# A change to a kernel

A Trainium2 kernel in raw Bass. Each change is traced through the code before it is run; then its result is given, and at the end why.

## The inputs

From the reference program:

~~~python
D_MODEL = 1024
BATCH = 1
SEQ = 512
DEPTH = 2
RMS_EPS = 1e-6
L2_EPS = 1e-6
CHUNK = 64
CONV_K = 4
GDN_HEADS = 4
GDN_DK = 128
GDN_DV = 128
HGRN_HEADS = 4
HGRN_DK = 128
HGRN_DV = 128
RET_HEADS = 4
RET_DK = D_MODEL // RET_HEADS
RET_DV = 2 * RET_DK
ROPE_BASE = 10000.0
N_GROUPS = 4
EXPERTS_PER_GROUP = 4
N_EXPERTS = N_GROUPS * EXPERTS_PER_GROUP
D_EXPERT = 256
TOP_K_INNER = 2
N_EVEN = (DEPTH + 1) // 2
N_ODD = DEPTH // 2
GDN_QK_W = GDN_HEADS * GDN_DK
GDN_V_W = GDN_HEADS * GDN_DV
GDN_CONV_W = 2 * GDN_QK_W + GDN_V_W
HGRN_K_W = HGRN_HEADS * HGRN_DK
HGRN_V_W = HGRN_HEADS * HGRN_DV
EVEN_SPLITS = (GDN_CONV_W, GDN_V_W, GDN_HEADS, GDN_HEADS, HGRN_K_W, HGRN_K_W, HGRN_V_W, HGRN_V_W)
EVEN_IN = sum(EVEN_SPLITS)
EVEN_MIX_W = GDN_V_W + HGRN_V_W
RET_QK_W = RET_HEADS * RET_DK
RET_V_W = RET_HEADS * RET_DV
ODD_SPLITS = (RET_QK_W, RET_QK_W, RET_V_W, RET_V_W)
ODD_IN = sum(ODD_SPLITS)
ODD_MIX_W = RET_V_W
kernel_name = 'hybrid_gdn_hgrn2_retnet_hmoe'
def setup_inputs(seed: int = 0) -> dict:
    key = jax.random.key(seed)
    ks = jax.random.split(key, 24)
    f32 = jnp.float32
    def normal(k, shape, scale):
        return scale * jax.random.normal(k, shape, f32)
    def gain(k, shape):
        return 1.0 + 0.02 * jax.random.normal(k, shape, f32)
    dt = jnp.exp(jax.random.uniform(ks[6], (N_EVEN, GDN_HEADS), f32, math.log(1e-3), math.log(1e-1)))
    return {
        'x': normal(ks[0], (BATCH, SEQ, D_MODEL), 1.0),
        'norm_mix_w': gain(ks[1], (DEPTH, D_MODEL)),
        'norm_ffn_w': gain(ks[2], (DEPTH, D_MODEL)),
        'even_w_in': normal(ks[3], (N_EVEN, D_MODEL, EVEN_IN), D_MODEL ** -0.5),
        'gdn_conv_w': normal(ks[4], (N_EVEN, CONV_K, GDN_CONV_W), CONV_K ** -0.5),
        'gdn_a_log': jnp.log(jax.random.uniform(ks[5], (N_EVEN, GDN_HEADS), f32, 1.0, 16.0)),
        'gdn_dt_bias': dt + jnp.log(-jnp.expm1(-dt)),
        'gdn_norm_w': gain(ks[7], (N_EVEN, GDN_DV)),
        'hgrn_lb_logits': normal(ks[8], (DEPTH + 1, HGRN_K_W), 0.1),
        'hgrn_norm_w': gain(ks[9], (N_EVEN, HGRN_DV)),
        'even_w_out': normal(ks[10], (N_EVEN, EVEN_MIX_W, D_MODEL), EVEN_MIX_W ** -0.5),
        'odd_w_in': normal(ks[11], (N_ODD, D_MODEL, ODD_IN), D_MODEL ** -0.5),
        'ret_norm_w': gain(ks[12], (N_ODD, RET_DV)),
        'odd_w_out': normal(ks[13], (N_ODD, ODD_MIX_W, D_MODEL), ODD_MIX_W ** -0.5),
        'router_c_w': normal(ks[14], (DEPTH, D_MODEL, N_GROUPS), D_MODEL ** -0.5),
        'router_c_b': normal(ks[15], (DEPTH, N_GROUPS), 0.01),
        'router_f_w': normal(ks[16], (DEPTH, D_MODEL, N_EXPERTS), D_MODEL ** -0.5),
        'router_f_b': normal(ks[17], (DEPTH, N_EXPERTS), 0.01),
        'moe_w_gate_up': normal(ks[18], (DEPTH, N_EXPERTS, D_MODEL, 2 * D_EXPERT), D_MODEL ** -0.5),
        'moe_w_down': normal(ks[19], (DEPTH, N_EXPERTS, D_EXPERT, D_MODEL), D_EXPERT ** -0.5),
        'final_norm_w': gain(ks[20], (D_MODEL,)),
    }
def setup_inputs(seed=0):
    import zlib
    import numpy as np
    out = dict(_drawn_inputs(seed))
    spreads = {}
    factors = {'hgrn_lb_logits': 8.0,
     'ret_norm_w': 4.38,
     'router_c_b': 4.778,
     'router_f_b': 4.415,
     'final_norm_w': 2.957}
    for name, (base, spread) in spreads.items():
        noise = np.random.default_rng([zlib.crc32(name.encode()), seed]).standard_normal(out[name].shape)
        drawn = base * np.exp(spread * noise) if base else spread * noise
        out[name] = jnp.asarray(drawn.astype(out[name].dtype))
    for name, factor in factors.items():
        out[name] = (out[name] * factor).astype(out[name].dtype)
    return out
~~~

## The kernel

This version passes the check below. Parts that the changes do not touch are left out, as marked.

~~~python
from contextlib import ExitStack
import concourse.bass as bass
from concourse import mybir
import numpy as np
F32 = mybir.dt.float32
F32R = mybir.dt.float32r
I32 = mybir.dt.int32
I8 = mybir.dt.int8
U32 = mybir.dt.uint32
ALU = mybir.AluOpType
ACT = mybir.ActivationFunctionType
AX = mybir.AxisListType
P = 128
# ... lines 14 to 31 left out
SLOT_TILES = NE + 7
# ... lines 33 to 48 left out
def ahead_of_rows(db, t):
    i = first_piece(db)
    return {0: [i + 3] if db != MOE_AT[0] else [], NT - 1: [i + 4, i + 5, i + 6]}.get(t, [])
# ... lines 52 to 86 left out
    for T in range(NT):
# ... lines 88 to 115 left out
    for T in range(NT + 1):
# ... lines 117 to 147 left out
        for T in range(NT):
# ... lines 149 to 177 left out
        T = step[1]
# ... lines 179 to 184 left out
        for T in Ts:
# ... lines 186 to 191 left out
        for T in Ts:
            out += [(("X", 3, T), "dve"), (("XT", 3, T), "dve")]
        for T in Ts:
            out += [(("B", T), "act"), (("BT", T), "act")]
        for T in Ts:
            out += [(("B2", T), "act")]
        for T in Ts:
            out += [(("N2", T), "dve")]
        for T in Ts:
            out += [(("IT", T), "act")]
        for T in Ts:
# ... lines 203 to 228 left out
def build(nc, a, out):
    ctx = ExitStack()
    with ctx:
        def sb(name, shape, dt=F32):
            return ctx.enter_context(nc.sbuf_tensor(name, shape, dt))
        def sem(name):
            return ctx.enter_context(nc.semaphore(name))
# ... lines 236 to 253 left out
        S = sb("state", [P, 512])
# ... lines 255 to 258 left out
        ar = sb("arena", [P, 22528])
# ... lines 260 to 262 left out
        ps = ctx.enter_context(nc.psum_tensor("ps", [P, 8, 512], F32))
        def reg(off, n):
            return ar[:, off:off + n]
        def v3(ap, k):
            return ap.rearrange("p (k n) -> p k n", k=k)
# ... lines 268 to 340 left out
        def s_(name):
            if name not in SEM:
                SEM[name] = sem(name)
            return SEM[name]
# ... lines 345 to 355 left out
                if MOE_PIECE[l] <= i < MOE_PIECE[l] + 6 * NE:
                    q = i - MOE_PIECE[l]
                    if q < 4:
                        return gate_up_src(l, 0, q)
                    if q >= 6 * NE - 2:
                        return down_src(l, NE - 1, q - (6 * NE - 2))
                    return moe_src(l, 0, *divmod(q - 4, 6))
            db = i // 4 if i < MOE_PIECE[0] else (i - 6 * NE) // 4
            kp = (i - first_piece(db)) % 4
            kind, which, c = BLOCKS[db]
            if kind.endswith("in"):
                w = a["even_w_in"][0] if kind == "even_in" else a["odd_w_in"][0]
                return w.rearrange("(p k) c -> p k c", k=KD)[:, 2 * kp:2 * kp + 2, c:c + 512]
            w = a["even_w_out"][0] if kind == "even_out" else a["odd_w_out"][0][DM * which:DM * which + DM]
            return w.rearrange("(k p) c -> p k c", p=P)[:, 2 * kp:2 * kp + 2, c:c + 512]
        def gate_up_src(l, e, j):
            w = a["moe_w_gate_up"][l].rearrange("e (p k) c -> p e k c", k=KD)
            return w[:, bass.ds(e, 1), 2 * j:2 * j + 2, :].squeeze(1) if not isinstance(e, int) else w[:, e, 2 * j:2 * j + 2, :]
        def down_src(l, e, hf):
            w = a["moe_w_down"][l].rearrange("e (k p) c -> p e k c", p=P)
            c = 512 * hf
            return w[:, bass.ds(e, 1), :, c:c + 512].squeeze(1) if not isinstance(e, int) else w[:, e, :, c:c + 512]
        def moe_src(l, e, par, q):
            return gate_up_src(l, e + (par + 1), q) if q < 4 else down_src(l, e + par, q - 4)
        def wait_lo(eng, i):
            eng.wait_ge(lo_dve if lo_by_dve(i) else lo_pool, lo_count(i))
        def wait_used(eng, i):
            db = i // 4 if i < MOE_PIECE[0] else (i - 6 * NE) // 4
            kp = i - first_piece(db)
            assert 0 <= kp < 4
            if kp == 3:
                eng.wait_ge(dense_ready, 4 * db + 4)
            else:
                eng.wait_ge(piece_used, 3 * db + kp + 1)
        def wait_spl_free(eng, i):
            j = i - NSPL
            for l, m in enumerate(MOE_PIECE):
                if m <= j < m + 6 * NE:
                    eng.wait_ge(s_("moe_used"), 6 * NE * l + j - m + 1)
                    return
            if j >= 0:
                wait_used(eng, j)
        def tile(name):
            return ps[:, 4 + SIDE_AT[name] % 4, :]
        def tile_is_ready(eng, name):
            eng.wait_ge(tile_ready, SIDE_AT[name] + 1)
        def tile_is_read(eng, name):
            eng.wait_ge(tile_read[SIDE[SIDE_AT[name]][1]], SIDE_READ[name])
        def hT_hi_count(name):
# ... lines 405 to 420 stand in the diff
                self.reads += 1
                self(ins, tile_read[self.who])
        def bc_h(ap, n=P):
            return ap.unsqueeze(2).broadcast_to([ap.shape[0], 4, n])
        def bc_m(ap, n=4):
            return ap.unsqueeze(1).broadcast_to([ap.shape[0], n, ap.shape[1]])
        def cols(T, w=P):
            return slice(T * w, T * w + w)
        def mm3(dst, lh, ll, rh, rl, first, last):
            nc.tensor.matmul(dst, lh, rh, start=first, stop=False)
            nc.tensor.matmul(dst, lh, rl, start=False, stop=False)
            return nc.tensor.matmul(dst, ll, rh, start=False, stop=last)
        NORM_W = [a["norm_mix_w"][0], a["norm_ffn_w"][0], a["norm_mix_w"][1], a["norm_ffn_w"][1], a["final_norm_w"]]
        def x_ready(n, T):
            if n == 0:
                return s_(f"x_loaded{T}"), 16
            if n in (1, 3):
                return dense_read["dve"], evac_count({1: 9, 3: 25}[n], T)
            return s_(f"moe_added{n // 2 - 1}"), T + 1
        RO = 12288
        Lst = reg(RO, 128)
        ones = reg(RO + 128, 128)
        lg = v3(reg(RO + 256, 80), 4)
        g0 = reg(RO + 356, 4)
        r_a = v3(reg(RO + 384, 16), 4)
        r_b = v3(reg(RO + 400, 16), 4)
        gm = v3(reg(RO + 416, 16), 4)
        r_c = reg(RO + 432, 64).rearrange("p (T g e) -> p T g e", T=4, g=4)
        fs = v3(reg(RO + 496, 16), 4)
        m1 = v3(reg(RO + 512, 16), 4)
        m2 = v3(reg(RO + 528, 16), 4)
        mx = reg(RO + 544, 4)
        mx2 = reg(RO + 548, 4)
        gp = reg(RO + 552, 4)
        ed = reg(RO + 556, 4)
        oh = [v3(reg(RO + 560 + 64 * n, 64), 4) for n in range(2)]
        anyh = v3(reg(RO + 3344, 64), 4)
        any80 = reg(RO + 3344, 80)
        ahead = v3(reg(RO + 3424, 64), 4)
        ahead80 = reg(RO + 3424, 80)
        slotv = v3(reg(RO + 752, 64), 4)
        tmp64 = v3(reg(RO + 816, 64), 4)
        ncnt = reg(RO + 880, 16)
        ovc = reg(RO + 896, 16)
        ovi = reg(RO + 912, 16)
        ovt = reg(RO + 928, 16)
        slotf = reg(RO + 944, 8)
        slots_u = reg(RO + 952, 8).bitcast(U32)
        tokv = reg(RO + 960, 8)
        first4 = reg(RO + 968, 4)
        hotB = v3(reg(RO + 1440, 1024), 8)
        hotA = v3(reg(RO + 2464, 8 * SLOT_TILES), 8)
        iotas = reg(RO + 2656, 24 + SLOT_TILES + P)
        iota8, offs16 = iotas[:, 0:8], iotas[:, 8:24]
        iotaA, iotaB = iotas[:, 24:24 + SLOT_TILES], iotas[:, 24 + SLOT_TILES:24 + SLOT_TILES + P]
        lgT = ar[0:20, RO + 2832:RO + 2832 + SEQ]
        slotA = reg(RO + 3520, 8)
        slotB = reg(RO + 3528, 8)
        sA_i, sB_i = reg(RO + 3536, 8).bitcast(U32), reg(RO + 3544, 8).bitcast(U32)
        lgb = ar[0:20, RO + 3552:RO + 3553]
        eidf = reg(RO + 996, 8)
        cmp7 = reg(RO + 1004, 112)
        rw = v3(reg(RO + 1120, 160), 8)
        w12 = small[:, 404:412]
        onesrow = reg(RO + 1408, 16)
        zero16 = reg(RO + 1424, 16)
        def overflow_flag(eng, l):
            eng.wait_ge(s_("slots_known"), l + 1)
            return eng.value_load(eid[0:1, 7:8], min_val=0, max_val=7)
        def overflow_sp(sp, l):
            n = overflow_flag(sp, l)
            with sp.If(n > 0):
                with sp.Fori(0, 7) as j:
                    sp.wait_ge(s_(f"ov_stored{l}"), j + 1)
                    settle(sp)
                    e = sp.value_load(eid[0:1, bass.ds(j, 1)], min_val=0, max_val=NE - 1)
                    wg = a["moe_w_gate_up"][l].rearrange("e (p k) c -> p e (k c)", k=KD)[:, bass.ds(e, 1), :].squeeze(1)
                    wd = a["moe_w_down"][l].rearrange("e (k p) c -> p e k c", p=P)[:, bass.ds(e, 1), :, :].squeeze(1)
                    sp.dma_start(ovWg.rearrange("p k c -> p (k c)"), wg).then_inc(s_(f"ov_w{l}"), 16)
                    sp.dma_start(ovWd, wd).then_inc(s_(f"ov_w{l}"), 16)
        def settle(eng):
            eng.wait_ge(hi_done, 1)
        gate_cell = sb("gate_cell", [P, 1])
        block = ctx.enter_context(nc.Block())
        @block.sync
        def _(sp):
            def load_x(T):
                sp.dma_start(X[:, T, :], a["x"][0].rearrange("(T p) d -> T p d", p=P)[T]).then_inc(s_(f"x_loaded{T}"), 16)
            load_x(0)
            sp.dma_start(ident[:, :], a["c_ident"]).then_inc(s_("ident_loaded"), 16)
            sp.dma_start(wb(0), NORM_W[0].rearrange("(a n) -> a n", a=1).broadcast_to([P, DM])).then_inc(s_("wb0_loaded"), 16)
            for T in range(1, NT):
                load_x(T)
            small_ones = [(U[:, :], a["c_U"]), (m16[:, :], a["c_m16"]), (moff[:, :], a["c_moff"]),
                  (lv_raw, a["c_lv"]), (resetm[:, :], a["c_reset"]),
                  (raw_vec[0:48, :], a["gdn_conv_w"][0].rearrange("j (g p) -> (j g) p", p=P)),
                  (raw_vec[48:60, :], a["hgrn_lb_logits"].rearrange("r (h p) -> (r h) p", p=P)),
                  (dtb, a["gdn_dt_bias"].broadcast_to([P, 4])), (alog, a["gdn_a_log"].broadcast_to([P, 4])),
                  (gnw[:, :], a["gdn_norm_w"].broadcast_to([P, P])), (hnw[:, :], a["hgrn_norm_w"].broadcast_to([P, P])),
# ... lines 520 to 526 stand in the diff
                    wait_lo(sp, before)
                if RAW_SLOTS[i] == NRAW and i < MOE_PIECE[1] + NRAW_MOE:
                    for l, m in enumerate(MOE_PIECE):
                        if i == m + NRAW:
                            sp.wait_ge(dense_ready, 4 * (MOE_AT[l] - 1))
                sp.dma_start(raw_at(i), piece_src(i)).then_inc(raw_loaded[RAW_SLOTS[i]], 16)
            def moe_loads(l):
                m = MOE_PIECE[l]
                for i in range(m, m + 16):
                    load(i)
                with sp.Fori(1, NE // 2 - 1) as it:
                    for j in range(12):
                        n = m + 4 + j
                        sp.wait_ge(lo_dve, it * 12 + (lo_count(n) - 12))
                        sp.dma_start(raw_at(n), moe_src(l, it * 2, j // 6, j % 6)).then_inc(raw_loaded[RAW_SLOTS[n]], 16)
                for i in range(m + 88, m + 6 * NE):
                    load(i)
            for i in range(MOE_PIECE[0]):
                load(i)
            moe_loads(0)
            after = MOE_PIECE[0] + 6 * NE
            for i in range(after, after + 4):
                load(i)
            overflow_sp(sp, 0)
            sp.wait_ge(s_("yp_loaded3"), 16)
            for i in range(after + 4, MOE_PIECE[1]):
                load(i)
            moe_loads(1)
            for i in range(MOE_PIECE[1] + 6 * NE, NPIECE):
                load(i)
            overflow_sp(sp, 1)
            for T in range(NT):
                sp.wait_ge(s_("h_ready"), 4 * 4 + T + 1)
                sp.dma_start(out[0].rearrange("(T p) d -> T p d", p=P)[T], htok(4)[:, T % 2, :]).then_inc(s_(f"out_stored{T % 2}"), 16)
            sp.wait_ge(s_("out_stored0"), 32)
            sp.wait_ge(s_("out_stored1"), 32)
        @block.gpsimd
        def _(pool):
            L = Line(pool, "pool")
            def lo(i):
                if i >= NPIECE or lo_by_dve(i):
                    return
                pool.wait_ge(hi_done, i + 1)
                wait_spl_free(pool, i)
                pool.tensor_tensor(wl[:, i % NSPL, :, :], raw_at(i), wh[:, i % NSPL, :, :].bitcast(F32),
                                   ALU.subtract).then_inc(lo_pool, 1)
            def first_lo(n):
                if n == 0:
                    for i in range(3):
                        lo(i)
# ... lines 577 to 666 left out
            pool.memset(mhalf, -0.5).then_inc(L.own, 1)
            L.n[L.own.name] = 1
            pool.wait_ge(L.own, 1)
            for _ in range(2):
                pool.nop().then_inc(s_("ysb_free"), 1)
            for step in SCHEDULE:
# ... lines 673 to 689 left out
                elif step[0] == "l2":
                    pool.wait_ge(s_("l2_r"), 8)
                    for T in range(NT):
                        k = v3(KT[:, T, :], 4)
                        pool.tensor_tensor(k, k, bc_h(rn[:, 16 + 4 * T:20 + 4 * T]), ALU.mult).then_inc(s_("k_normed"), 1)
# ... lines 695 to 706 left out
        def _(act):
# ... lines 708 to 715 left out
            def dense_tile(db, t):
                act.wait_ge(dense_ready, 4 * db + t + 1)
                return ps[:, t, :]
            def consts():
                act.wait_ge(s_("consts_loaded"), 16 * 12)
# ... lines 721 to 752 left out
            def load_wb(n):
                act.dma_start(wb(n), NORM_W[n].rearrange("(a n) -> a n", a=1).broadcast_to([P, DM])).then_inc(s_("wb_loaded"), 16)
# ... lines 755 to 799 left out
            def gdn_inverse(pr):
                Ts = (2 * pr, 2 * pr + 1)
                def copy(name, dst, after=None):
                    tile_is_ready(act, name)
                    if after is not None:
# ... lines 805 to 836 left out
            def hgrn(step):
                n = {"hdiag": 0, "hlevel": step[1] + 1 if len(step) > 1 else 0}.get(step[0])
                if n is not None:
# ... lines 840 to 917 left out
            def moe(l):
# ... lines 919 to 924 left out
                def silu(E, par, count):
                    act.wait_ge(used, count)
                    act.activation(sg[:, par, :], ps[:, par, 0:FE], ACT.Silu).then_inc(s_("silu_done"), 1)
# ... lines 928 to 934 left out
                def expert(it, par):
# ... lines 936 to 944 left out
                    act.activation(HTH[:, 4 + par, 0:256], ps[:, 6, 0:256], ACT.Copy).then_inc(s_("aT_hi"), 1)
# ... lines 946 to 955 left out
                    for hf in range(2):
                        act.wait_ge(used, it * 12 + (6 * NE * l + 6 * par + 4 + n0 + hf + 1))
                        act.activation(ysb[:, par, 512 * hf:512 * hf + 512], ps[:, 2 + hf, :], ACT.Copy).then_inc(s_("y_read"), 1)
# ... lines 959 to 968 left out
                with act.If(n > 0):
                    with act.Fori(0, 7) as j:
                        for g in range(2):
                            act.wait_ge(s_(f"ov_xT{l}"), j * 2 + (g + 1))
                            act.activation(hTf[:, 4 * g:4 * g + 4, 0:P], v3(ps[:, 4 + g, :], 4), ACT.Copy).then_inc(s_(f"ov_xTr{l}"), 1)
                        act.wait_ge(s_(f"ov_gu{l}"), j + 1)
                        act.activation(sg[:, 0, :], ps[:, 0, 0:FE], ACT.Silu).then_inc(s_(f"ov_silu{l}"), 1)
                        act.wait_ge(s_(f"ov_aT{l}"), j + 1)
                        act.activation(hTf[:, 0:2, P:2 * P], ps[:, 6, 0:256].rearrange("p (k n) -> p k n", k=2), ACT.Copy).then_inc(s_(f"ov_aTr{l}"), 1)
                        for hf in range(2):
                            act.wait_ge(s_(f"ov_yp{l}"), j * 2 + (hf + 1))
                            act.activation(ysb[:, 0, 512 * hf:512 * hf + 512], ps[:, 2 + hf, :], ACT.Copy).then_inc(s_(f"ov_y{l}"), 1)
# ... lines 981 to 984 left out
            def xT_hi(l, e, par):
                for g in range(2):
                    act.wait_ge(s_("xT_ready"), e * 2 + (32 * l + g + 1))
                    act.activation(HTH[:, 2 * par + g, :], ps[:, 4 + g, :], ACT.Copy).then_inc(s_("xT_hi"), 1)
            for _ in range(2):
                act.nop().then_inc(s_("y_read"), 1)
            for step in SCHEDULE:
# ... lines 992 to 994 left out
                elif k == "norm":
                    norm(step[1])
                    if step[1] == 2:
                        for n, (dst, src) in enumerate(((cos_t, a["c_cos"]), (sin_t, a["c_sin"]), (rnw, a["ret_norm_w"].broadcast_to([P, RDV])))):
# ... lines 999 to 1005 left out
                    pass
                elif k == "gates":
                    gates_act()
                elif k == "tok":
                    tok(step[1], step[2])
                elif k == "l2":
                    l2()
                elif k == "gdn_decay":
                    gdn_decay(step[1])
                elif k == "gdn_x1":
                    gdn_x1(step[1])
                elif k == "gdn_inverse":
                    gdn_inverse(step[1])
                elif k == "fcum":
                    fcum(step[1])
                elif k == "evac_gate":
                    evac(step[1], (step[2],))
                elif k == "scan":
                    scan_out("so", step[1], 0)
                elif k == "hscan":
                    scan_out("ho", step[1], 512)
                elif k == "onorm":
                    onorm(*step[1:])
                elif k in ("hdiag", "hlevel", "hstate"):
                    hgrn(step)
                elif k == "evac":
                    if step[1] in (8, 24):
                        l = int(step[1] == 24)
                        load_wb(2 * l + 1)
                        for dst, src in ((Lst, a["c_Lst"]), (iotas, a["c_iota"]),
                                         (lgb[0:4, :], a["router_c_b"][l].rearrange("(a n) -> a n", n=1)),
                                         (lgb[4:20, :], a["router_f_b"][l].rearrange("(a n) -> a n", n=1)),
                                         (rw[:, :, 0:4], a["router_c_w"][l].rearrange("(p k) c -> p k c", k=KD)),
                                         (rw[:, :, 4:20], a["router_f_w"][l].rearrange("(p k) c -> p k c", k=KD)),
                                         (tokv, a["c_tok"]), (first4, a["c_first"])):
                            act.dma_start(dst, src).then_inc(s_("router_loaded"), 16)
                    if evac_engine(step[1]) == "act":
                        evac(step[1])
                elif k == "yT":
                    yT(*step[1:])
                elif k == "score":
                    h = step[1]
                    if h > 0:
                        act.wait_ge(tile_read["dve"], SIDE_READ[("sc", h - 1, NT - 1)])
                    act.dma_start(DH, a["c_decay"][h]).then_inc(s_("dh_loaded"), 16)
                elif k == "ro":
                    ro(step[1])
                elif k == "moe":
                    hi(MOE_PIECE[step[1]] + 3)
                    moe(step[1])
# ... lines 1056 to 1061 stand in the diff
                tile_is_ready(dve, "vec")
                D.read(dve.tensor_copy(vec[:, :], tile("vec")[:, 0:60]), "vec")
                D(dve.tensor_copy(lvmask[:, :, :], lv_raw))
                lb3 = vec[:, 48:60]
                D(tt(lbs[:, 0:4], lb3[:, 0:4], lb3[:, 4:8], ALU.max))
                D(tt(lbs[:, 0:4], lbs[:, 0:4], lb3[:, 8:12], ALU.max))
                D(tt(v3(lbt[:, 0:12], 3), v3(lb3, 3), bc_m(lbs[:, 0:4], 3), ALU.subtract), s_("lb_args"))
                dve.wait_ge(s_("lb_exp"), 1)
                D(tt(lbs[:, 4:8], lbt[:, 0:4], lbt[:, 4:8], ALU.add))
                D(tt(lbs[:, 4:8], lbs[:, 4:8], lbt[:, 8:12], ALU.add))
                D(dve.reciprocal(lbs[:, 4:8], lbs[:, 4:8]))
                D(tt(lbs[:, 8:12], lbt[:, 0:4], lbs[:, 4:8], ALU.mult))
                D(ts(c1, lbs[:, 8:12], -0.5, 0.5, ALU.mult, ALU.add))
                D(tt(c2, lbs[:, 8:12], c1, ALU.add))
                dve.wait_ge(s_("wba_hi"), 1)
                D(tt(wba_l[:, :, :], wba_raw, wba_h[:, :, :].bitcast(F32), ALU.subtract), s_("wba_lo"))
            def combine(l, T):
                dve.wait_ge(s_(f"yp_loaded{T}"), 16 * (l + 1))
                D(stt(X[:, T, :], YP[:, T, 0, :], w12[:, 2 * T:2 * T + 1], X[:, T, :], ALU.mult, ALU.add))
                D(stt(X[:, T, :], YP[:, T, 1, :], w12[:, 2 * T + 1:2 * T + 2], X[:, T, :], ALU.mult, ALU.add), s_(f"moe_added{l}"))
            def norm(n):
                moe_l = n // 2 - 1 if n in (2, 4) else None
                if moe_l is not None:
                    combine(moe_l, 0)
                    combine(moe_l, 1)
                if n == 0:
                    dve.wait_ge(s_("wb0_loaded"), 16)
                else:
                    dve.wait_ge(s_("wb_loaded"), 16 * n)
                for T in range(NT):
                    if T >= 2:
                        if n < 4:
                            tile_is_ready(dve, ("hT", n, T - 2, 1))
                        if n in (1, 3):
                            dve.wait_ge(s_(f"h_stored{T % 2}"), 32 * (n // 2) + 16)
                        if n == 4:
                            dve.wait_ge(s_(f"out_stored{T % 2}"), 16)
                    dve.wait_ge(s_("norm_r"), 4 * n + T + 1)
                    D(stt(htok(n)[:, T % 2, :], X[:, T, :], rs[:, T:T + 1], wb(n), ALU.mult, ALU.mult), s_("h_ready"))
                    if moe_l is not None and T + 2 < NT:
                        combine(moe_l, T + 2)
                    if n in (0, 2) and T >= 1:
                        lo_tiles(("hT", n, T - 1), T - 1)
                if n in (0, 2):
                    lo_tiles(("hT", n, 3), 3)
            def lo_tiles(name, T):
                for g in range(2):
                    nm = name + (g,)
                    dve.wait_ge(s_("hT_hi_made"), hT_hi_count(nm))
                    D.read(tt(HTL[:, 4 * g:4 * g + 4, cols(T)], v3(tile(nm), 4), HTH[:, 4 * g:4 * g + 4, cols(T)].bitcast(F32),
                              ALU.subtract), nm)
            def gate_inputs():
# ... lines 1114 to 1116 left out
                D(ts(spt, zsp, -1.0, None, ALU.mult))
                D(tt(esp, zsp, spt, ALU.max))
                D(dve.tensor_copy(v3(beta, 4), ba[:, :, 0:4]), s_("z_ready"))
            def gates():
                dve.wait_ge(s_("gate_exp"), 3)
                D(ts(spt, esp, 1.0, None, ALU.add), s_("sp_ready"))
                D(ts(beta, beta, 0.5, 0.5, ALU.mult, ALU.add))
# ... lines 1124 to 1136 left out
            def l2():
                for T in range(NT):
                    dve.wait_ge(s_("l2_r"), T + 1)
                    D(tt(v3(Y0[:, T, 0:512], 4), v3(Y0[:, T, 0:512], 4), bc_h(rn[:, 4 * T:4 * T + 4]), ALU.mult), s_("q_normed"))
            def gdn_decay(T):
# ... lines 1142 to 1145 left out
                D(tt(v3(PA[1][:, q, :], 4), v3(gb, 4), bc_h(gc[:, h4]), ALU.subtract))
                D(ts(PA[0][:, q, :], PA[1][:, q, :], 0.0, None, ALU.max))
                D(ts(PA[1][:, q, :], PA[1][:, q, :], 0.0, None, ALU.min), s_("g_args"))
# ... lines 1149 to 1151 left out
                D(tt(v3(PA[0][:, q, :], 4), v3(PA[0][:, q, :], 4), bc_h(beta[:, h4]), ALU.mult))
# ... lines 1153 to 1164 left out
            def gdn_x1(T):
# ... lines 1166 to 1169 left out
                D(tt(v3(PA[9][:, q, :], 4), v3(VT[:, T, :], 4), bc_h(beta[:, h4]), ALU.mult))
                D(tt(v3(PA[10][:, q, :], 4), v3(KT[:, T, :], 4), bc_h(bege[:, h4]), ALU.mult))
                D(tt(v3(KT[:, T, :], 4), v3(KT[:, T, :], 4), bc_h(kde[:, h4]), ALU.mult), s_("vk_ready"))
# ... lines 1173 to 1186 left out
            def scan(c):
# ... lines 1188 to 1191 left out
                D(tt(v3(Stmp[:, :], 4), v3(S[:, :], 4), bc_h(egl[:, c, :]), ALU.mult))
# ... lines 1193 to 1196 left out
            def onorm(w, Ts):
# ... lines 1198 to 1201 left out
                D(ts(oss[:, a_:b_], oss[:, a_:b_], 1.0 / DK, EPS, ALU.mult, ALU.add), s_("o_ms"))
            def oscale(w, Ts):
                dve.wait_ge(s_("o_r"), onorm_count(w, Ts))
                for T in Ts:
                    y = v3(Y0[:, T, 512 * w:512 * w + 512], 4)
                    D(tt(y, y, bc_h(ors[:, 4 * T:4 * T + 4]), ALU.mult))
# ... lines 1208 to 1212 left out
            def level_args(n):
                if n == len(LEVELS):
                    b = halves(HBf, CH // 2)
                    D(tt(halves(LE, CH // 2), b[:, :, CH - 1:CH].broadcast_to([P, 2048 // CH, CH]), b, ALU.subtract), s_("lv_args"))
# ... lines 1217 to 1219 left out
                ref = b[:, :, s - 1:s].broadcast_to([P, 2048 // (2 * s), s])
# ... lines 1221 to 1244 left out
            def hscan(c):
                D(tt(v3(Stmp[:, :], 4), v3(S[:, :], 4), bc_h(v3(LE, 4)[:, :, CH * c + CH - 1]), ALU.mult))
# ... lines 1247 to 1253 left out
            def evac(db, ts_=tuple(range(4))):
# ... lines 1255 to 1266 left out
                elif which == "hf":
                    for t in range(4):
                        dense_read_by_act(db, t)
                        D(ts(HB[:, t, :], HK[:, t, :], c1[:, t:t + 1], c2[:, t:t + 1], ALU.mult, ALU.add), s_("f_ready"))
                        D(ts(HK[:, t, :], HB[:, t, :], -1.0, 1.0, ALU.mult, ALU.add))
                elif which in ("z", "hg"):
                    wgt = gnw if which == "z" else hnw
                    w = int(which == "hg")
                    for t in ts_:
                        dense_read_by_act(db, t)
                        z = zt[:, t % 2, :]
                        y = Y0[:, t, 512 * w:512 * w + 512]
                        D(tt(v3(z, 4), v3(z, 4), bc_m(wgt[:, :]), ALU.mult))
                        D(tt(y, y, z, ALU.mult), s_("z_used"))
                elif kind == "odd_in" and which[0] in ("rq", "rk"):
                    dst = RQ if which[0] == "rq" else RK
                    dve.wait_ge(s_("ret_consts"), 48)
                    for hh in range(2):
                        dense_read_by_act(db, 2 * hh + 1)
                        D(tt(dst[:, hh, 0, :], rtmp[:, 0, :], cos_t, ALU.mult))
                        D(tt(rprod, rtmp[:, 1, :], sin_t, ALU.mult))
                        D(tt(dst[:, hh, 0, :], dst[:, hh, 0, :], rprod, ALU.subtract))
                        D(tt(dst[:, hh, 1, :], rtmp[:, 0, :], sin_t, ALU.mult))
                        D(tt(rprod, rtmp[:, 1, :], cos_t, ALU.mult), s_("rot_done"))
                        D(tt(dst[:, hh, 1, :], dst[:, hh, 1, :], rprod, ALU.add), s_("rot_ready"))
                elif kind == "odd_in" and which[0] == "rg":
                    h = which[1]
                    dve.wait_ge(s_("ro_r"), h + 1)
                    for t in range(4):
                        dense_read_by_act(db, t)
                        y = Y1[:, t, h * RDV:(h + 1) * RDV]
                        D(stt(y, y, ors[:, t:t + 1], gt[:, t % 2, :], ALU.mult, ALU.mult))
                        D(tt(y, y, rnw, ALU.mult), s_("g_used"))
                elif kind.endswith("out"):
                    for t in range(4):
                        dve.wait_ge(dense_ready, 4 * db + t + 1)
                        x = X[:, t, c0:c0 + 512]
                        D(tt(x, x, ps[:, t, :], ALU.add), dense_read["dve"])
            def score(h):
                dve.wait_ge(s_("dh_loaded"), 16 * (h + 1))
                if h > 0:
                    tile_is_ready(dve, ("ro", h - 1, NT - 1))
                for J in range(NT):
                    n = SEQ - P * J
                    tile_is_ready(dve, ("sc", h, J))
                    D.read(tt(RAT[:, J, 0:n], tile(("sc", h, J))[:, 0:n], DH[:, 0:n], ALU.mult), ("sc", h, J))
            def ro(h):
                tile_is_read(dve, ("ro", h, NT - 1))
                D(ts(oss[:, 0:4], oss[:, 0:4], 1.0 / RDV, EPS, ALU.mult, ALU.add), s_("ro_ms"))
            def pick_first(dst, eq):
                D(tt(eq, eq, bc_m(first4), ALU.mult))
                D(dve.tensor_reduce(mx2, eq, AX.X, ALU.max))
                D(tt(dst, eq, bc_h(mx2, 4), ALU.is_equal))
# ... lines 1320 to 1328 stand in the diff
                dve.wait_ge(s_("r_lg"), l + 1)
# ... lines 1330 to 1336 stand in the diff
                D(dve.tensor_reduce(fs, r_c.rearrange("p T g e -> p T e g"), AX.X, ALU.add))
                D(dve.tensor_reduce(mx, fs, AX.X, ALU.max))
                D(tt(r_b, fs, bc_h(mx, 4), ALU.is_equal))
                pick_first(m1, r_b)
                D(stt(fs, m1, -1e30, fs, ALU.mult, ALU.add))
                D(dve.tensor_reduce(ed, fs, AX.X, ALU.max))
                D(tt(r_b, fs, bc_h(ed, 4), ALU.is_equal))
# ... lines 1344 to 1350 stand in the diff
                D(tt(ahead[:, 2, :], ahead[:, 1, :], anyh[:, 1, :], ALU.add))
                D(tt(ahead[:, 3, :], ahead[:, 2, :], anyh[:, 2, :], ALU.add))
                D(tt(ahead80[:, 64:80], ahead[:, 3, :], anyh[:, 3, :], ALU.add), s_("r_any"))
                dve.wait_ge(s_("r_exp"), 2 * l + 2)
                D(dve.tensor_reduce(gp, r_a, AX.X, ALU.add))
                D(ts(mx, ed, 1.0, None, ALU.add))
                D(tt(gp, gp, mx, ALU.mult))
                w = v3(w12, 4)
# ... lines 1359 to 1365 stand in the diff
                D(stt(ovc, ncnt, 384.0, ovc, ALU.is_gt, ALU.add))
                D(dve.tensor_tensor_scan(ovi, onesrow, ovc, 0.0, ALU.mult, ALU.add))
                D(tt(ovt, ovi, ovc, ALU.subtract))
                D(ts(ovt, ovt, 128.0, 128.0 * NE - 128.0, ALU.mult, ALU.add))
                D(tt(ovt, ovt, offs16, ALU.subtract))
                D(ts(tmp64, slotv, 128.0, None, ALU.is_ge))
                D(tt(tmp64, tmp64, bc_m(ovt), ALU.mult))
                D(tt(slotv, slotv, tmp64, ALU.add))
                D(tt(slotv, slotv, bc_m(offs16), ALU.add))
                for n in range(2):
# ... lines 1376 to 1386 stand in the diff
                D(dve.tensor_reduce(eidf[:, 0:7], v3(cmp7, 7), AX.X, ALU.add))
                D(ts(eidf[:, 0:7], eidf[:, 0:7], float(NE - 1), None, ALU.min))
                D(dve.tensor_copy(eidf[:, 7:8], ovi[:, 15:16]))
                D(dve.tensor_copy(eid[:, :], eidf[0:1, :]), s_("slots_known"))
                dve.wait_ge(s_("r_rows"), l + 1)
                D(ts(idx[:, 1, :], ps[:, 7, 0:SLOT_TILES], EMPTY, None, ALU.add))
                D(ts(idx[:, 0, :], idx[:, 1, :], 1, None, ALU.logical_shift_right), s_("rows_known"))
            def xT_lo(l, e, par):
                for g in range(2):
                    dve.wait_ge(s_("xT_hi"), e * 2 + (32 * l + g + 1))
                    tt(HTL[:, 2 * par + g, :], ps[:, 4 + g, :], HTH[:, 2 * par + g, :].bitcast(F32), ALU.subtract).then_inc(s_("xT_lo"), 1)
            def moe(l):
                m = MOE_PIECE[l]
                route(l)
                def lo_in(n, it=0):
                    dve.wait_ge(hi_done, it * 12 + (n + 1))
                    tt(wl[:, n % NSPL, :, :], raw_at(n), wh[:, n % NSPL, :, :].bitcast(F32),
                       ALU.subtract).then_inc(lo_dve, 1)
                def gated(E, par):
                    dve.wait_ge(s_("silu_done"), E + 1)
                    tt(aact[:, par, :], sg[:, par, :], ps[:, par, FE:2 * FE], ALU.mult).then_inc(s_("act_done"), 1)
                xT_lo(l, 0, 0)
                lo_in(m + 4)
                lo_in(m + 5)
                xT_lo(l, 1, 1)
                lo_in(m + 6)
                gated(16 * l, 0)
                def expert(it, par):
                    E = it * 2 + (16 * l + par)
                    b = m + 4 + 6 * par
                    last = isinstance(it, int)
                    dve.wait_ge(s_("aT_hi"), E + 1)
                    tt(HTL[:, 4 + par, 0:256], ps[:, 6, 0:256], HTH[:, 4 + par, 0:256].bitcast(F32), ALU.subtract)\
                        .then_inc(s_("aT_lo"), 1)
                    if not last or par == 0:
                        for j in (3, 4, 5, 6):
                            lo_in(b + j, it)
                        gated(E + 1, 1 - par)
                        lo_in(b + 7, it)
                        if not last:
                            xT_lo(l, it * 2 + (par + 2), par)
                            lo_in(b + 8, it)
                with dve.Fori(0, NE // 2 - 1) as it:
                    for par in range(2):
                        expert(it, par)
                for par in range(2):
                    expert(NE // 2 - 1, par)
                n = overflow_flag(dve, l)
                with dve.If(n > 0):
                    with dve.Fori(0, 7) as j:
                        dve.wait_ge(s_(f"ov_silu{l}"), j + 1)
                        tt(aact[:, 0, :], sg[:, 0, :], ps[:, 0, FE:2 * FE], ALU.mult).then_inc(s_(f"ov_act{l}"), 1)
            for sm, n in ((s_("act_done"), 2), (s_("xT_lo"), 2), (s_("aT_lo"), 1), (lo_dve, 4)):
                for _ in range(n):
                    dve.nop().then_inc(sm, 1)
# ... lines 1442 to 1490 left out
        def _(pe):
# ... lines 1492 to 1505 left out
            def norm(n):
                for T in range(NT):
# ... lines 1508 to 1516 left out
                    if n in (1, 3) and T % 2 == 1:
# ... lines 1518 to 1522 left out
                        for k in range(KD):
                            ins = mm(ps[0:20, 3, c], rw[:, k, :], hTf[:, k, c], start=k == 0, stop=k == KD - 1)
# ... lines 1525 to 1554 left out
            def hT_ready(db, t=NT - 1):
                last = {0: ("hT", 0), 8: ("yT", 0, 0), 10: ("hT", 2), 22: ("yT", 1, 0), 24: ("yT", 1, 1)}.get(db)
                if last:
                    tile_is_read(pe, last + (t, 1))
            def rows(db, t):
                hT_ready(db, t)
                pe.wait_ge(dense_read[evac_engine(db - 1)], evac_count(db - 1, t))
                for kp in range(4):
# ... lines 1563 to 1566 left out
                    for k2 in range(2):
                        k = 2 * kp + k2
                        ins = mm3(ps[:, t, :], HTH[:, k, cols(t)], HTL[:, k, cols(t)], wh[:, i % NSPL, k2, :], wl[:, i % NSPL, k2, :],
# ... lines 1570 to 1573 left out
            def piece(db, kp):
# ... lines 1575 to 1582 left out
                for t in range(NT):
                    if kp == 0 and db > 0:
                        pe.wait_ge(dense_read[evac_engine(db - 1)], evac_count(db - 1, t))
                    for k2 in range(2):
                        k = 2 * kp + k2
                        first, last = kp == 0 and k2 == 0, kp == 3 and k2 == 1
                        if feature:
                            c = cols(t) if kind == "even_in" else slice(256 * (t // 2) + t % 2, 256 * (t // 2 + 1), 2)
                            ins = mm3(ps[:, t, :], wh[:, sl, k2, c], wl[:, sl, k2, c], HTH[:, k, :], HTL[:, k, :], first, last)
                        else:
                            ins = mm3(ps[:, t, :], HTH[:, k, cols(t)], HTL[:, k, cols(t)], wh[:, sl, k2, :], wl[:, sl, k2, :], first, last)
# ... lines 1594 to 1610 left out
            def gdn_decay(T):
                tile_is_read(pe, ("qb", T))
                tile_is_read(pe, ("kb", T))
                four(("Gb", T), lambda o, h: mm(o, gg[:, 4 * T + h:4 * T + h + 1].broadcast_to([P, P]), U[:, :], start=True, stop=True))
# ... lines 1615 to 1635 left out
                            tile_is_read(pe, ("P", 1, T) if r == 2 else ("PT", 2, T))
# ... lines 1637 to 1731 left out
            def xT(l, e, par, loads):
                pe.wait_ge(s_(f"xg_loaded{par}"), loads)
                for g in range(2):
                    pe.wait_ge(s_("xT_lo"), e * 2 + (32 * l + g + 1))
                    for j in range(4):
                        ins = tr(ps[:, 4 + g, cols(j)], xg[:, par, 4 * g + j:DM:KD], ident[:, :])
                    ins.then_inc(s_("xT_ready"), 1)
            def moe(l):
# ... lines 1740 to 1743 left out
                for T in range(NT):
                    ins = tr(ps[:, 7, 20 * T:20 * T + 20], lgT[:, cols(T)], ident[0:20, 0:20])
                ins.then_inc(s_("r_lg"), 1)
                pe.wait_ge(s_("r_any"), l + 1)
                mm(ps[:, 7, 0:80], Lst, any80, start=True, stop=False)
                ins = mm(ps[:, 7, 0:80], ones, ahead80, start=False, stop=True)
                ins.then_inc(s_("r_pos"), 1)
                pe.wait_ge(s_("r_hot"), l + 1)
                for n in range(8):
                    ins = mm(ps[:, 7, 0:SLOT_TILES], hotB[:, n, :], hotA[:, n, :], start=n == 0, stop=n == 7)
# ... lines 1754 to 1761 left out
                def gate_up(par, j, n, it=0):
                    sl = split_ready(n, it)
                    for k2 in range(2):
                        k = 2 * j + k2
                        a_ = 2 * par + k // 4
                        ins = mm3(ps[:, par, :], HTH[:, a_, cols(k % 4)], HTL[:, a_, cols(k % 4)], wh[:, sl, k2, :], wl[:, sl, k2, :],
# ... lines 1768 to 1778 left out
                def expert(it, par):
# ... lines 1780 to 1784 left out
                    for k in range(2):
                        ins = tr(ps[:, 6, cols(k)], aact[:, par, cols(k)], ident[:, :])
# ... lines 1787 to 1796 left out
                    for hf in range(2):
                        sl = split_ready(b + n0 + hf, it)
                        pe.wait_ge(s_("y_read"), E * 2 + (hf + 1))
                        for k in range(2):
                            ins = mm3(ps[:, 2 + hf, :], HTH[:, 4 + par, cols(k)], HTL[:, 4 + par, cols(k)], wh[:, sl, k, :], wl[:, sl, k, :],
# ... lines 1802 to 1810 left out
                with pe.If(n > 0):
                    pe.wait_ge(s_("xT_lo"), 32 * (l + 1) + 2)
                    with pe.Fori(0, 7) as j:
                        pe.wait_ge(s_(f"ov_x{l}"), j * 16 + 16)
                        pe.wait_ge(s_(f"ov_w{l}"), j * 32 + 32)
                        for g in range(2):
                            for q in range(4):
                                ins = tr(ps[:, 4 + g, cols(q)], xg[:, 0, 4 * g + q:DM:KD], ident[:, :])
                            ins.then_inc(s_(f"ov_xT{l}"), 1)
                        pe.wait_ge(s_(f"ov_xTr{l}"), j * 2 + 2)
                        for k in range(KD):
                            ins = mm(ps[:, 0, :], hTf[:, k, 0:P], ovWg[:, k, :], start=k == 0, stop=k == KD - 1)
                        ins.then_inc(s_(f"ov_gu{l}"), 1)
                        pe.wait_ge(s_(f"ov_act{l}"), j + 1)
                        for k in range(2):
                            ins = tr(ps[:, 6, cols(k)], aact[:, 0, cols(k)], ident[:, :])
                        ins.then_inc(s_(f"ov_aT{l}"), 1)
                        pe.wait_ge(s_(f"ov_aTr{l}"), j + 1)
                        for hf in range(2):
                            for k in range(2):
                                ins = mm(ps[:, 2 + hf, :], hTf[:, k, P:2 * P], ovWd[:, k, 512 * hf:512 * hf + 512], start=k == 0, stop=k == 1)
                            ins.then_inc(s_(f"ov_yp{l}"), 1)
            pe.wait_ge(s_("ident_loaded"), 16)
            for step in SCHEDULE:
                k = step[0]
                if k == "consts":
                    pe.wait_ge(s_("consts_loaded"), 16 * 12)
# ... lines 1838 to 1875 left out
def shape_constants():
# ... lines 1877 to 1883 left out
    c["c_reset"] = np.broadcast_to(np.arange(SEQ) % CH != 0, (P, SEQ))
    T, j = np.arange(NT), np.arange(2)
    c["c_tok"] = (2 * (P * T[None, :, None] + i[:, None, None]) + j[None, None, :]).reshape(P, 8) - EMPTY
    c["c_first"] = np.broadcast_to(np.array([4, 3, 2, 1]), (P, 4))
    c["c_iota"] = np.broadcast_to(np.concatenate([np.arange(8), P * np.arange(NE), np.arange(SLOT_TILES), i]), (P, 24 + SLOT_TILES + P))
# ... lines 1889 to 1915 left out
~~~

## The check

Each version is built for the chip and then run in the instruction-level simulator with its race detector on. The run must end, and the outputs must be finite and agree with the reference within bounds. A version can fail by a data race, a semaphore race, a deadlock, NaN or inf, wrong values, a read of memory that it has not written, or a refusal by the build. The simulator fills memory that was never written with NaN and refuses most reads of bytes that still belong to an earlier tile.

## Change 1, to the kernel above

~~~diff
--- before.py
+++ after.py
@@ -405,16 +405,24 @@
             made = [n for n, _ in SIDE if n[0] == "yT" or (n[0] == "hT" and n[1] in (0, 2))]
             return made.index(name) + 1
         class Line:
+            def go(self, ins):
+                ins.then_inc(self.own, 1)
+                self.n[self.own.name] = self.n.get(self.own.name, 0) + 1
+                self.gone = True
             def __init__(self, eng, who):
                 self.eng, self.who = eng, who
                 self.own = s_(f"{who}_line")
                 self.n = {}
                 self.reads = 0
+                self.gone = False
             def __call__(self, ins, on=None):
                 sm = on if on is not None else self.own
                 ins.then_inc(sm, 1)
                 self.n[sm.name] = self.n.get(sm.name, 0) + 1
                 self.eng.wait_ge(sm, self.n[sm.name])
+                if self.gone and sm is not self.own:
+                    self.eng.wait_ge(self.own, self.n[self.own.name])
+                self.gone = False
             def read(self, ins, name):
                 assert SIDE[SIDE_AT[name]][1] == self.who, name
                 assert SIDE_READ[name] == self.reads + 1, (name, SIDE_READ[name], self.reads)
@@ -520,7 +528,6 @@
                   (wba_raw, a["even_w_in"][0].rearrange("(p k) c -> p k c", k=KD)[:, :, 2048:2056])]
             for dst, src in small_ones:
                 sp.dma_start(dst, src).then_inc(s_("consts_loaded"), 16)
-            sp.wait_ge(s_("consts_loaded"), 16 * 12)
             def load(i):
                 before = raw_before(i)
                 if before is not None:
@@ -1056,6 +1063,7 @@
         @block.vector
         def _(dve):
             D = Line(dve, "dve")
+            go = D.go
             tt, ts, stt = dve.tensor_tensor, dve.tensor_scalar, dve.scalar_tensor_tensor
             def consts():
                 D(dve.memset(S[:, :], 0.0))
@@ -1320,9 +1328,9 @@
             def route(l):
                 D(dve.memset(ar[:, 7168:9216], 0.0), s_("xg_cleared"))
                 dve.wait_ge(s_("router_loaded"), 128 * (l + 1))
-                D(dve.memset(ones, 1.0))
+                go(dve.memset(ones, 1.0))
                 D(dve.memset(ahead[:, 0, :], 0.0))
-                D(dve.memset(onesrow, 1.0))
+                go(dve.memset(onesrow, 1.0))
                 D(dve.memset(any80[:, 64:80], 0.0))
                 dve.wait_ge(s_("r_logits"), l + 1)
                 D(ts(lgT, ps[0:20, 3, :], lgb, None, ALU.add), s_("r_lgT"))
@@ -1330,7 +1338,7 @@
                 D(dve.tensor_copy(lg, v3(ps[:, 7, 0:80], 4)))
                 c, f = lg[:, :, 0:4], lg[:, :, 4:20]
                 D(dve.tensor_reduce(mx, c, AX.X, ALU.max))
-                D(tt(r_b, c, bc_h(mx, 4), ALU.is_equal))
+                go(tt(r_b, c, bc_h(mx, 4), ALU.is_equal))
                 D(tt(r_a, c, bc_h(mx, 4), ALU.subtract), s_("r_cexp"))
                 pick_first(gm, r_b)
                 D(tt(r_c, f.rearrange("p T (g e) -> p T g e", g=4), gm.unsqueeze(3).broadcast_to([P, 4, 4, 4]), ALU.mult))
@@ -1344,7 +1352,7 @@
                 pick_first(m2, r_b)
                 D(tt(ed, ed, mx, ALU.subtract), s_("r_eexp"))
                 for n, m in enumerate((m1, m2)):
-                    D(tt(oh[n].rearrange("p T (g e) -> p T g e", g=4), gm.unsqueeze(3).broadcast_to([P, 4, 4, 4]),
+                    (go if n == 0 else D)(tt(oh[n].rearrange("p T (g e) -> p T g e", g=4), gm.unsqueeze(3).broadcast_to([P, 4, 4, 4]),
                          m.unsqueeze(2).broadcast_to([P, 4, 4, 4]), ALU.mult))
                 D(tt(anyh, oh[0], oh[1], ALU.add))
                 D(dve.tensor_copy(ahead[:, 1, :], anyh[:, 0, :]))
@@ -1359,7 +1367,7 @@
                 D(dve.reciprocal(w[:, :, 0], gp))
                 D(tt(w[:, :, 1], w[:, :, 0], ed, ALU.mult))
                 dve.wait_ge(s_("r_pos"), l + 1)
-                D(dve.tensor_copy(slotv, v3(ps[:, 7, 0:64], 4)))
+                go(dve.tensor_copy(slotv, v3(ps[:, 7, 0:64], 4)))
                 D(dve.tensor_copy(ncnt, ps[:, 7, 64:80]))
                 D(ts(ovc, ncnt, 128.0, None, ALU.is_gt))
                 D(stt(ovc, ncnt, 256.0, ovc, ALU.is_gt, ALU.add))
@@ -1376,11 +1384,11 @@
                     D(tt(tmp64, oh[n], slotv, ALU.mult))
                     D(dve.tensor_reduce(v3(slotf, 4)[:, :, n], tmp64, AX.X, ALU.add))
                 D(dve.tensor_copy(slots_u, slotf))
-                D(ts(sA_i, slots_u, 7, None, ALU.logical_shift_right))
+                go(ts(sA_i, slots_u, 7, None, ALU.logical_shift_right))
                 D(ts(sB_i, slots_u, P - 1, None, ALU.bitwise_and))
-                D(dve.tensor_copy(slotA, sA_i))
+                go(dve.tensor_copy(slotA, sA_i))
                 D(dve.tensor_copy(slotB, sB_i))
-                D(tt(hotB, iotaB.unsqueeze(1).broadcast_to([P, 8, P]), slotB.unsqueeze(2).broadcast_to([P, 8, P]), ALU.is_equal))
+                go(tt(hotB, iotaB.unsqueeze(1).broadcast_to([P, 8, P]), slotB.unsqueeze(2).broadcast_to([P, 8, P]), ALU.is_equal))
                 D(tt(hotA, iotaA.unsqueeze(1).broadcast_to([P, 8, SLOT_TILES]), slotA.unsqueeze(2).broadcast_to([P, 8, SLOT_TILES]), ALU.is_equal))
                 D(tt(hotA, hotA, tokv.unsqueeze(2).broadcast_to([P, 8, SLOT_TILES]), ALU.mult), s_("r_hot"))
                 D(tt(v3(cmp7, 7), bc_m(ovi, 7), iota8[:, 0:7].unsqueeze(2).broadcast_to([P, 7, 16]), ALU.is_le))
~~~

### Trace

1. The hunks in order.
- `Line` gains `go`: increment `own`, count it, set `gone`, no wait. `__init__` sets `gone = False`. `__call__` adds a wait on `own` when `gone` is set and the increment went to another semaphore, then clears `gone`.
- The sync block loses `sp.wait_ge(s_("consts_loaded"), 16 * 12)` between the twelve small loads and the first `load(i)`.
- The vector block binds `go = D.go`.
- `route` uses `go` for `ones`, `onesrow`, `r_b` (first use), `oh[0]`, `slotv`, `sA_i`, `slotA` and `hotB`. Operands and shapes do not change.

2. Does the count of `own` stay right? Suppose `dve_line` stands at 40. `go` issues an instruction with +1 and the count becomes 41. The next `D` on `own` counts 42 and waits for 42. Only these two increments are outstanding, so 42 needs both, whichever completes first. For a `D` on another semaphore, the code waits for that one and then for `self.n[self.own.name]`, which is 41 and includes the `go`. The key exists because `go` wrote it. `D.read` passes through `__call__` as well. Lines for other engines start with `gone` False and behave as before.

3. Can a later wait be met by the wrong increment? Every printed `go` is followed by one `D` before any further `go`, and each wait names the full total issued so far. No smaller value of `own` is awaited while two increments are pending, so the wait has only one way to be met.

4. Memsets. `ones` is RO+128 to RO+256; its neighbour `ahead[:, 0, :]` is RO+3424 to RO+3440. They are disjoint, and both are complete at the wait. `onesrow` is RO+1408 to RO+1424; `any80[:, 64:80]` is RO+3408 to RO+3424, disjoint too. PE reads `ones` after `r_any`, whose instruction is issued many waits later. For l = 1 the order after router loads is the same `router_loaded` wait as before.

5. `go(tt(r_b, ...))` writes RO+400 to RO+416 and reads `lg` and `mx`. The next instruction writes `r_a` at RO+384 to RO+400 and signals `r_cexp`. This is the case where the semaphore is not `own`. Might `pick_first(gm, r_b)` read an unfinished `r_b`? Its first instruction is `D(tt(eq, eq, bc_m(first4), ALU.mult))`, a same-engine read after write, which the Trainium skill's VectorE page says the drain does not make safe. The added branch waits on `own` before that instruction issues. ACT, woken by `r_cexp`, has been promised `r_a`, and that increment rides on the instruction that writes it.

6. The `oh` loop. n = 0 uses `go` and writes RO+560 to RO+624; n = 1 uses `D` and writes RO+624 to RO+688. Both read `gm`, and one reads `m1`, the other `m2`. `gm`, `m1` and `m2` were completed by earlier waits, the last of them being the `r_eexp` one. `D(tt(anyh, oh[0], oh[1], ALU.add))` follows the wait on both.

7. `slotv` (RO+752 to RO+816) and `ncnt` (RO+880 to RO+896) both read bank 7 on the same engine after `r_pos`. Could PE write bank 7 while the unwaited copy still reads? PE's next bank 7 matmul waits `r_hot`, which is incremented only by an instruction issued after the `ncnt` wait. Two reads by one engine form no collision between engines, so the bank stays safe.

8. The integer part. `sA_i` is RO+3536 to RO+3544 and `sB_i` is RO+3544 to RO+3552; both read `slots_u`, already waited. `slotA` is RO+3520 to RO+3528 and `slotB` RO+3528 to RO+3536; each reads an index half covered by the previous `D`. Neither second instruction writes what the first reads.

9. `hotB` is RO+1440 to RO+2464. `SLOT_TILES` is `NE + 7`, with NE = 16 from the inputs, so 23; `hotA` is 184 columns, RO+2464 to RO+2648. `iotas` begins at RO+2656 and runs 175 columns to RO+2831. Nothing overlaps. Could PE read `hotB` early? It waits on `r_hot`, carried by the third instruction (`hotA` times `tokv`). The second, `D` on `own`, has waited for `hotB` as well before the third is issued. This closes the large unwaited write.

10. The removed SP wait. Its effects were to hold back the weight loads and, by transitivity, to put all raw loads after the constants.
- Counting: the list has U, m16, moff, lv, reset, two raw_vec parts, dtb, alog, gnw, hnw and wba, twelve loads. The printed waits ask for `16 * 12` = 192, the full total, so no partial value is trusted. The skill's DMA page warns about intermediate values with DMAs sharing a semaphore; none is used in the printed lines.
- Destinations: might `raw_at(i)` for the first pieces overlap a constant such as `lv_raw`? The definitions are left out. An overlap with the first unguarded loads would already race in the earlier version, since its wait covered only arrival and not the reads, for instance `D(dve.tensor_copy(lvmask[:, :, :], lv_raw))`. Slots reused later wait on `wait_lo`, and the `NRAW` slot also on `dense_ready`, produced by PE after its own constants step.

11. Who relied on the transitive order through `raw_loaded`? PE waits `s_("consts_loaded"), 16 * 12` at step `consts`, and ACT's `consts()` waits the same. DVE reads `lv_raw` after `tile_is_ready(dve, "vec")`, which PE makes from `raw_vec`, so behind PE's wait. GpSimd's printed residual work reads only raw pieces and `wh`; its other reads of constants are partly left out, but the printed `l2` step depends on results downstream of those waits. `ident` and `wb(0)` have their own semaphores, and PE waits `ident_loaded` before the schedule.

12. Could dropping the wait deadlock or disturb the queue? SP only issues sooner, and the remaining waits are unchanged, so no new dependency arises. Each raw load still increments its own `raw_loaded` slot. DMAs of constants and the first weight loads may now finish in any order; their semaphores are distinct, and step 10 found no new conflict of destinations.

13. Weighing. No fault was found. The riskiest new access in `route` is the read of `r_b` in `pick_first`, closed by `self.eng.wait_ge(self.own, self.n[self.own.name])`. The remaining doubt is an unprinted reader of a constant that had leaned on the removed SP wait; the printed consumers have their own waits. The forecast is a pass.

Verdict before the run: it passes the check (chance of passing: 91 in 100).

### Result

The version passed the check.

## Why change 1 passed

A near version failed with a data race:

~~~text
RaceCondition: Single-core race (core 0)
READ(arena) without proper synchronization with prior op WRITE(arena) which is DVE instruction #387, but this READ is only synchronized with DVE instructions through #386.
Prior Instruction I-4508 : DVE TensorTensor wait:S[r_eexp]>=1 out=[dt.float32@arena_set+12848:[[22528, 128], [1, 64]]] in=[dt.float32@arena_set+12704:[[22528, 128], [1, 16], [0, 4]], dt.float32@arena_set+12800:[[22528, 128], [4, 4], [0, 4], [1, 4]]] op=AluOpType.mult  update:S[dve_line]++1
[cut]
~~~

From that version to this one:

~~~diff
--- before.py
+++ after.py
@@ -409,4 +409,5 @@
                 ins.then_inc(self.own, 1)
                 self.n[self.own.name] = self.n.get(self.own.name, 0) + 1
+                self.gone = True
             def __init__(self, eng, who):
                 self.eng, self.who = eng, who
@@ -414,4 +415,5 @@
                 self.n = {}
                 self.reads = 0
+                self.gone = False
             def __call__(self, ins, on=None):
                 sm = on if on is not None else self.own
@@ -419,4 +421,7 @@
                 self.n[sm.name] = self.n.get(sm.name, 0) + 1
                 self.eng.wait_ge(sm, self.n[sm.name])
+                if self.gone and sm is not self.own:
+                    self.eng.wait_ge(self.own, self.n[self.own.name])
+                self.gone = False
             def read(self, ins, name):
                 assert SIDE[SIDE_AT[name]][1] == self.who, name
@@ -1348,5 +1353,5 @@
                 D(tt(ed, ed, mx, ALU.subtract), s_("r_eexp"))
                 for n, m in enumerate((m1, m2)):
-                    go(tt(oh[n].rearrange("p T (g e) -> p T g e", g=4), gm.unsqueeze(3).broadcast_to([P, 4, 4, 4]),
+                    (go if n == 0 else D)(tt(oh[n].rearrange("p T (g e) -> p T g e", g=4), gm.unsqueeze(3).broadcast_to([P, 4, 4, 4]),
                          m.unsqueeze(2).broadcast_to([P, 4, 4, 4]), ALU.mult))
                 D(tt(anyh, oh[0], oh[1], ALU.add))
~~~

The easiest place to break is the pair of one-hot products in `route`. `D(tt(anyh, oh[0], oh[1], ALU.add))` reads both. In the passing version `(go if n == 0 else D)` makes the second product count both increments of `dve_line` and wait for the full total, so both writes are complete before the add.

The near version used `go` for both, leaving no wait between them and the add. Its message names the write at arena+12848, which is 12288+560, `oh[0]`, with inputs at +12704 (`gm`) and +12800 (`m1`). The read is ordered only through #386, one before #387. The reader is not named; likely it is the `anyh` add.

The `gone` branch is a different guard. The near version lacked it, yet the report does not stop at the earlier `r_b`, whose following `D` waits only on `r_cexp`. The words "through #386" suggest, without proving it, that the checker lets a wait on a later Vector instruction cover earlier ones. A version with only that branch missing was not run.

The deciding rule is in the message, and partly in the VectorE skill page: a same-engine read after write on the Vector engine needs a wait or an explicit drain. The other `go` calls each have a `D` before their result is read.

The trace in hindsight. The forecast was right. Step 6 decided it: the `D` at n = 1 waits for both products before `anyh`. Step 13 ranked the `r_b` read as riskiest, but the near run, without the `gone` branch, was reported at `oh[0]`. Steps 10 to 12 rested on left-out lines: where `raw_at(i)` and the constants lie, the unprinted readers of constants, and the order of `SCHEDULE`. The pass settles for the simulator that removing the SP wait on `consts_loaded` leaves no reported race or deadlock; it settles nothing about the chip.

To carry over. When a wait after a Vector write is deferred to a following instruction, check that a full-count wait stands between that write and its first reader, especially where a loop issues several writes and the reader comes straight after it.
